# A change to a kernel

A Trainium2 kernel in raw Bass. Each change is traced through the code before it is run; then its result is given, and at the end why.

## The inputs

From the reference program:

~~~python
D_MODEL = 1024
BATCH = 1
SEQ = 512
DEPTH = 2
DEC_BATCH = 8
DEC_SEQ = 1
PAST_LEN = 4096
PAGE_SIZE = 128
ML_HEADS = 4
ML_DH = 128
ML_W = ML_HEADS * ML_DH
GLA_HEADS = 4
GLA_DK = 64
GLA_DV = 128
GLA_KW = GLA_HEADS * GLA_DK
GLA_VW = GLA_HEADS * GLA_DV
GLA_RANK = 16
GLA_TAU = 16.0
POOL_GROUPS = 4
POOL_GDIM = 128
POOL_W = POOL_GROUPS * POOL_GDIM
POOL_WINDOWS = (2, 4, 8, 16)
POOL_BUF = 15
N_BRANCH = 3
CHUNK = 64
D_FF = 2816
N_EXPERTS = 8
TOP_K = 2
D_FF_EXPERT = 1408
N_DENSE = (DEPTH + 1) // 2
N_MOE = DEPTH // 2
EPS = 1e-6
NEG = -1e30
IN_SPLITS = (ML_W, ML_W, ML_W, ML_HEADS, ML_HEADS, ML_W,
             GLA_KW, GLA_KW, GLA_VW, GLA_RANK, GLA_VW,
             POOL_W, N_BRANCH * D_MODEL)
D_IN = sum(IN_SPLITS)
kernel_name = 'hybrid_mlstm_gla_pool_decoder_step'
~~~

The reference program's inputs, by name, type and shape:

~~~text
x_prompt: float32 [1, 512, 1024]
x_sample: float32 [8, 1, 1024]
state_mlstm_C: float32 [2, 8, 4, 128, 128]
state_mlstm_n: float32 [2, 8, 4, 128]
state_mlstm_m: float32 [2, 8, 4]
state_gla_S: float32 [2, 8, 4, 64, 128]
state_pool_buf: float32 [2, 8, 15, 512]
norm1_g: float32 [2, 1024]
w_in: float32 [2, 1024, 7192]
mlstm_if_bias: float32 [2, 2, 4]
mlstm_norm_g: float32 [2, 512]
gla_gate_w: float32 [2, 16, 256]
gla_gate_b: float32 [2, 256]
gla_norm_g: float32 [2, 512]
pool_w: float32 [2, 4, 128, 128]
pool_scale: float32 [2, 512]
w_branch: float32 [2, 3, 512, 1024]
w_out: float32 [2, 1024, 1024]
norm2_g: float32 [2, 1024]
ffn_wg: float32 [1, 1024, 2816]
ffn_wu: float32 [1, 1024, 2816]
ffn_wd: float32 [1, 2816, 1024]
router_w: float32 [1, 1024, 8]
moe_wg: float32 [1, 8, 1024, 1408]
moe_wu: float32 [1, 8, 1024, 1408]
moe_wd: float32 [1, 8, 1408, 1024]
final_norm_g: float32 [1024]
~~~

## The kernel

This version passes the check below. Parts that the changes do not touch are left out, as marked.

~~~python
from contextlib import ExitStack
import numpy as np
import concourse.bass as bass
from concourse import mybir
F32 = mybir.dt.float32
F32R = mybir.dt.float32r
ALU = mybir.AluOpType
ACT = mybir.ActivationFunctionType
AX = mybir.AxisListType
P = 128
DEPTH = 2
D = 1024
KT = D // P
NP_TOK, NS_TOK = 512, 8
# ... lines 15 to 22 left out
E = 8
NJ = 16
FE_TILES = 1408 // P
CAP = 160
WIDE = 192
# ... lines 28 to 44 left out
ROUTER = LAYER1 + S_MIX
MOE0 = ROUTER + 1
# ... lines 47 to 62 left out
C_ID, C_ONE, C_NEG, C_KEEP, C_SEL, C_INV, C_IOTA = 0, 128, 256, 384, 512, 1024, 1088
C_PART = C_IOTA + WIDE
C_TIE, C_EPS, C_HM = C_PART + 2 * NJ, C_PART + 2 * NJ + 64, C_PART + 2 * NJ + 65
# ... lines 66 to 69 left out
        self.sem, self.end, n = sem, {}, 0
# ... lines 71 to 74 left out
    def after(self, name, rep=0):
        return rep * self.total + self.end[name]
# ... lines 77 to 80 left out
    before = sum(place(m) == place(n) for m in range(n + 1))
# ... lines 82 to 95 left out
def decoder(nc, slabs, x_in, vectors, if_bias, gate_w, pool_w, consts, ml_m0, ml_n0, ml_C0,
# ... lines 97 to 99 left out
    def sb(name, shape, dt=F32, where=ctx):
        return where.enter_context(nc.sbuf_tensor(name, shape, dt))
    def sem(name):
        return ctx.enter_context(nc.semaphore(name))
    ps = ctx.enter_context(nc.psum_tensor("ps", [P, 8, 512], F32))
# ... lines 105 to 120 left out
    ones = con[:, C_ONE:C_ONE + P]
    neg_mask = con[:, C_NEG:C_NEG + P]
    keep_mask = con[:, C_KEEP:C_KEEP + P]
    select = con[0:H, C_SEL:C_SEL + H * P].rearrange("k (r c) -> k r c", c=P)
    inv_count = con[:, C_INV:C_INV + 64].rearrange("p (g t) -> p g t", t=16)
    iota = con[:, C_IOTA:C_IOTA + WIDE]
    part_index = con[:, C_PART:C_PART + 2 * NJ].rearrange("p (j a) -> p j a", a=2)
    tie = con[:, C_TIE:C_TIE + 64].rearrange("p (e j) -> p e j", j=8)
    eps = con[:, C_EPS:C_EPS + 1]
# ... lines 130 to 165 left out
    S = sb("S", [P, 2, P], where=gla_a)
# ... lines 167 to 228 left out
    moe = ExitStack()
    second = sb("second", [P, 5, D], where=moe)
# ... lines 231 to 235 left out
    xt = sb("xt", [P, 5, D], where=moe)
    yt = sb("yt", [P, 2, D], where=moe)
    hg = sb("hg", [P, KT, 2 * CAP], F32R, where=moe)
    rs_col = sb("rs_col", [P, 5], where=moe)
    lrow = sb("lrow", [E, T], where=moe)
# ... lines 241 to 246 stand in the diff
    red = sb("red", [P, 5], where=moe)
    passes = sb("passes", [P, E], where=moe)
    ends = sb("ends", [P, E], where=moe)
    slot_base = sb("slot_base", [P, E], where=moe)
    slot = sb("slot", [P, 5, E], where=moe)
# ... lines 252 to 263 left out
    gsum = sb("gsum", [P, CAP], where=moe)
    usum = sb("usum", [P, CAP], where=moe)
    msig = sb("msig", [P, CAP], where=moe)
    ma = sb("ma", [P, 2, CAP], where=moe)
    ma_parts = sb("ma_parts", [P, 2, 2 * CAP], F32R, where=moe)
# ... lines 269 to 278 left out
    rs_steps, rs_col_steps = sem("rs_steps"), sem("rs_col_steps")
    mixed_hi_ready, mixed_lo_ready = sem("mixed_hi_ready"), sem("mixed_lo_ready")
    small_scaled = sem("small_scaled")
    gain_diag_ready, gain_row_ps, gain_row_ready = sem("gain_diag"), sem("gain_row_ps"), sem("gain_row")
# ... lines 283 to 288 left out
        sem(n) for n in ("st_S", "st_C", "st_nm", "st_Cs", "st_ns", "st_Ss", "st_pu", "st_y", "st_keep"))
    g = Steps(sem("gla"), loga_pe=1, y=2, abs=2, exp=1, ln=1, loga=1, scan=8, diff=8, clip=1, e=5,
              qk=11, turn=TT, copy=TT, turnk=TT, copyk=TT + 1)
    gc = Steps(sem("gla_chunk"), att=1, mask=1, sin=2, o=1, ocopy=1, su=4, ns=2)
    dg = Steps(sem("gla_decode"), scaled=2, add=1, o=1, oc=1)
    ones_beside = sem("ones_beside")
    rows = Steps(sem("rows"), gates=2, abs=2, exp=1, ln=1, logf=1, b=1, a=1, M=1, m=2, enm=1,
                 inter=1, smax=1, sdiff=3, sexp=1, turn=1, turned=5)
    ml = Steps(sem("mlstm"), turn=1, copies=2, dm=1, exps=7, scol=1, sc01=1, p01=2, sc23=1, p23=2,
               vw=1, out=1, cst=2, absd=1, maxd=1, rec=1,
               scaled=TT, back=1, h=1)
# ... lines 300 to 316 left out
    sig_ready, act_hi, act_lo = sem("sig_ready"), sem("act_hi"), sem("act_lo")
    rt = Steps(sem("routing"), logits=1, turn=1, lt=2, cmp=2, tie=1, rank=1, sum=1, picks=3, mask=1,
               counted=1, pass1=1, pass2=1, pass3=1, ends=1, first=1, base=1, slot=1, prod=1, sumslot=1,
               index=1, past=1, expert=1, tables=3)
# ... lines 321 to 327 stand in the diff
    hg_hi_ready, hg_lo_ready = sem("hg_hi_ready"), sem("hg_lo_ready")
    m_sum, m_sig, m_gate, m_up, m_act = (sem(n) for n in ("m_sum", "m_sig", "m_gate", "m_up", "m_act"))
    table_loaded, lt_cleared = sem("table_loaded"), sem("lt_cleared")
    m_hi, m_lo = sem("m_hi"), sem("m_lo")
# ... lines 332 to 350 left out
        at = N_GATES * l + k
# ... lines 352 to 374 left out
    def hg_part(b, lo):
        return hg[:, 4 * b:4 * b + 4, CAP * lo:CAP * lo + P].rearrange("p (b a) c -> p b a c", a=2)
    def out_sums():
        return ps[:, 6:8, 0:2 * (P + 1)].rearrange("p a (b c) -> p a b c", c=P + 1)[:, :, :, P]
    def gathered_rest():
        return ps[:, 2:4, P:2 * P].rearrange("p a (b c) -> p a b c", c=REST)
    def hg_rest(lo):
        return hg[:, :, CAP * lo + P:CAP * (lo + 1)].rearrange("p (b a) c -> p a b c", a=2)
# ... lines 383 to 389 stand in the diff
        return gain_row[0:tile_rows(i), P * i:P * i + tile_rows(i)]
    def gain_of(r):
        return vec[:, r // 2, (V_N1, V_N2)[r % 2]:][:, 0:KT]
    def halves(ap):
# ... lines 394 to 399 left out
    def _(sp):
# ... lines 401 to 410 left out
        for i in range(2):
            half = slice(i * KT // 2, (i + 1) * KT // 2)
# ... lines 413 to 425 left out
        sp.wait_ge(rt.sem, rt.after("tables"))
# ... lines 427 to 444 left out
    def _(pool):
# ... lines 446 to 450 left out
        def pool_average(l, gi):
            w, tt_op = WINDOWS[gi], nc.gpsimd.tensor_tensor
            src, shift = br[:, 8 + gi, 0:NP_TOK], 1
            for level in range(gi + 1):
                to = pa[:, level % 2]
# ... lines 456 to 472 left out
        for l in range(DEPTH):
# ... lines 474 to 498 left out
            pool.wait_ge(rows.sem, rows.after("turned", l))
# ... lines 500 to 548 left out
            for k in range(N_GATES):
# ... lines 550 to 556 left out
                at, back = gate_back(l, k)
                pool.dma_start(gs[:, at], gates_kept[l, k]).then_inc(back[0], 16)
# ... lines 559 to 567 left out
        def load_rows(first):
            pool.dma_start(rows_in[:], slots[bass.ds(first, P)]).then_inc(rows_loaded, 16)
            for b in range(4):
                pool.dma_start(rest_in[REST * b:REST * (b + 1)],
                               slots[bass.ds(first + P, REST), D // 4 * b:D // 4 * (b + 1)]).then_inc(
                                   rows_loaded, 16)
        pool.wait_ge(rt.sem, rt.after("index"))
        nc.gpsimd.memset(rst[:], 0.0).then_inc(rst_cleared, 1)
        pool.dma_start(yt[0:1, 0, 0:64], consts[0:1, 0:64]).then_inc(y_stored, 16)
        for i in range(5):
            rws = slice(0, tile_rows(i))
            pool.wait_ge(h_rows_ready, i + 1)
            for k in range(2):
# ... lines 581 to 587 stand in the diff
            pool.wait_ge(y_main, j + 2)
            pool.dma_start(slots[bass.ds(j * CAP, P)], yt[:, 0]).then_inc(landed, 16)
            pool.wait_ge(y_added, j + 2)
            pool.dma_start(slots[bass.ds(j * CAP + P, REST)], yt[0:REST, 1]).then_inc(landed, 16)
        def rows_back(to, k, i, landed):
            rws = slice(0, tile_rows(i))
            pool.indirect_dma_start(to[rws, i], None, slots,
                                    bass.IndirectOffsetOnAxis(ap=order[rws, k, i:i + 1], axis=0)).then_inc(
                                        landed[i], 16)
        with pool.Fori(0, last) as j:
            pool.wait_ge(gathered, j * 2 + 2)
            load_rows(j * CAP + CAP)
            store_y(j, y_stored)
        pool.wait_ge(gathered, last * 2 + 2)
        load_rows(last * CAP + CAP)
# ... lines 603 to 612 left out
        for i in range(5):
            rows_back(second, 1, i, second_in)
    @block.scalar
    def _(act):
        def split_hi(n, j=0):
            act.wait_ge(arrived[place(n)], arrivals(n, j))
            if n >= SPL:
                act.wait_ge(slab_done, j * turn(n) + (n - SPL + 1))
            nc.scalar.activation(w_hi[:, n % SPL], raw[:, place(n)], ACT.Copy).then_inc(hi_ready, 1)
        def out_done(n):
            act.wait_ge(slab_done, n + 1)
        def gained_hi(r, kk, ready):
            act.wait_ge(*ready)
            nc.scalar.activation(h_hi[:, kk], x[:, kk], ACT.Copy,
                                 scale=gain_of(r)[:, kk:kk + 1]).then_inc(h_hi_ready, 1)
# ... lines 628 to 632 left out
        def norm(r):
            act.wait_ge(ssq_ready, r + 1)
            nc.scalar.activation(halves(rs[:, 0]), ps[:, 4:6, 0:HALF], ACT.Ln, bias=eps,
                                 scale=1.0 / D).then_inc(rs_steps, 1)
            act.wait_ge(rs_steps, 2 * r + 1)
            nc.scalar.activation(rs[:, 0], rs[:, 0], ACT.Exp, scale=-0.5).then_inc(rs_steps, 1)
# ... lines 639 to 652 left out
        def gla(l):
# ... lines 654 to 659 left out
            nc.scalar.activation(dec[:], dec[:], ACT.Exp, scale=-1.0).then_inc(g.sem, 1)
            act.wait_ge(rows.sem, rows.after("abs", l))
            nc.scalar.activation(row_M[:], row_M[:], ACT.Exp, scale=-1.0).then_inc(rows.sem, 1)
            act.wait_ge(g.sem, g.after("exp", l))
            nc.scalar.activation(dec[:], dec[:], ACT.Ln, bias=1.0).then_inc(g.sem, 1)
            fill(2)
            act.wait_ge(rows.sem, rows.after("exp", l))
            nc.scalar.activation(row_M[:], row_M[:], ACT.Ln, bias=1.0).then_inc(rows.sem, 1)
# ... lines 668 to 671 left out
            nc.scalar.activation(ge[:, 0], mid, ACT.Exp, scale=1.0 / 16).then_inc(g.sem, 1)
            nc.scalar.activation(ge[:, 1], end, ACT.Exp, scale=1.0 / 16).then_inc(g.sem, 1)
            nc.scalar.activation(ea[:], la[:, :, NP_TOK:T], ACT.Exp, scale=1.0 / 16).then_inc(g.sem, 1)
            act.wait_ge(g.sem, g.after("clip", l) + 3)
            nc.scalar.activation(dec[:, :, 0:NP_TOK], la[:, :, 0:NP_TOK], ACT.Exp,
                                 scale=1.0 / 16).then_inc(g.sem, 1)
            act.wait_ge(g.sem, g.after("clip", l) + 4)
            nc.scalar.activation(la[:, :, 0:NP_TOK], la[:, :, 0:NP_TOK], ACT.Exp,
                                 scale=-1.0 / 16).then_inc(g.sem, 1)
            fill(2)
            for tt in range(TT):
                act.wait_ge(g.sem, g.after("turn", l))
                nc.scalar.activation(gvt[:, tt], ps[:, 4 + tt], ACT.Copy).then_inc(g.sem, 1)
            fill(1)
            act.wait_ge(g.sem, g.after("turnk", l))
            nc.scalar.activation(gv8[:], ps[0:NS_TOK, 4:8, 256:256 + P], ACT.Copy).then_inc(g.sem, 1)
            for tt in range(TT):
                act.wait_ge(g.sem, g.after("turnk", l))
                nc.scalar.activation(gkt[:, tt], ps[:, 4 + tt, 0:256], ACT.Copy).then_inc(g.sem, 1)
            fill(1)
            for tt in range(TT):
# ... lines 693 to 695 left out
                nc.scalar.activation(br[:, 4:8, token_tile(tt)],
                                     ps[:, 6, :].rearrange("p (h t) -> p h t", t=P),
                                     ACT.Copy).then_inc(gc.sem, 1)
                if tt == 2:
                    act.wait_ge(rows.sem, rows.after("m", l))
                    nc.scalar.activation(row_f[:, 0:NP_TOK], row_b[:, 0:NP_TOK], ACT.Exp,
                                         scale=-1.0).then_inc(rows.sem, 1)
# ... lines 703 to 705 left out
        def mlstm(l):
            act.wait_ge(rows.sem, rows.after("sdiff", l))
            nc.scalar.activation(w3[:], w3[:], ACT.Exp).then_inc(rows.sem, 1)
            fill(4)
            for h in range(H):
# ... lines 711 to 713 left out
                nc.scalar.activation(kt[:], ps[:, 4].rearrange("p (a d) -> p a d", d=P),
                                     ACT.Copy).then_inc(ml.sem, 1)
# ... lines 716 to 725 left out
                nc.scalar.activation(C_t[:, h], ps[:, 5, 0:P], ACT.Copy).then_inc(ml.sem, 1)
                nc.scalar.activation(n_row[:, h * P:(h + 1) * P], ps[0:1, 5, P:2 * P],
                                     ACT.Copy).then_inc(ml.sem, 1)
# ... lines 729 to 731 left out
                for tt in range(TT):
                    c = (P + 1) * (tt % 2)
                    nc.scalar.activation(out_rows[:, tt], ps[:, 6 + tt // 2, c:c + P], ACT.Copy,
                                         scale=den[:, tt:tt + 1]).then_inc(ml.sem, 1)
# ... lines 736 to 741 left out
        def pool_out(l, gi):
            act.wait_ge(po.sem, po.after(f"mm{gi}", l))
            act.wait_ge(st_pu, 16 * (l + 1))
            nc.scalar.activation(halves(br[:, 8 + gi]), ps[:, 4:6, 0:HALF], ACT.Copy,
                                 scale=vec[:, l, V_PS + gi:V_PS + gi + 1]).then_inc(po.sem, 1)
        def head_norm(l):
            act.wait_ge(ds.sem, ds.after("h", H * l + H - 1))
            for t in range(9):
# ... lines 750 to 759 left out
                if t > 0:
                    b, i = (t - 1) % 2, 8 * l + t - 1
                    act.wait_ge(hn_ssq, i + 1)
                    nc.scalar.activation(halves(mixed[:, t - 1]), ps[:, 4 + 2 * b:6 + 2 * b, 0:HALF],
                                         ACT.Ln, bias=eps, scale=1.0 / P).then_inc(hn_ln, 1)
            act.wait_ge(hn_ln, 8 * (l + 1))
            for t in range(0, 8, 2):
                nc.scalar.activation(mixed[:, t:t + 2], mixed[:, t:t + 2], ACT.Exp,
                                     scale=-0.5).then_inc(hn_rs, 1)
# ... lines 769 to 777 left out
        def gate_sigmoid(l, k):
            at, back = gate_back(l, k)
            act.wait_ge(*back)
            if H <= k < 2 * H:
                to = mixed[:, k - H]
            else:
                to = gs[:, at]
            nc.scalar.activation(to, gs[:, at], ACT.Sigmoid).then_inc(gate_sig, 1)
        def gates(l):
            for k in range(AHEAD):
                gate_sigmoid(l, k)
            for j in range(2 * H):
# ... lines 790 to 795 left out
                nc.scalar.activation(br_hi[:, j], br[:, j], ACT.Copy).then_inc(br_hi_ready, 1)
                gate_sigmoid(l, j + AHEAD)
        def merge(l, nb, ob):
            def mixed_high(mp):
                act.wait_ge(mix_steps, 16 * l + 4 * (mp + 1))
                for kk in (2 * mp, 2 * mp + 1):
                    nc.scalar.activation(mixed_hi[:, kk], mixed[:, kk], ACT.Copy).then_inc(
# ... lines 803 to 812 left out
            for m in range(KT):
                split_hi(nb + S_OUT + m + 2)
# ... lines 815 to 818 left out
                if l == 1 and m == 2:
                    act.wait_ge(gain_row_ps, 1)
                    nc.scalar.activation(gain_row[:].rearrange("p (a d) -> p a d", a=2), ps[:, 6:8],
                                         ACT.Copy).then_inc(gain_row_ready, 1)
        def hidden_tiles(nf, of, j, tiles):
            for t in range(tiles):
                split_hi(nf + 2 * t + 2, j)
                act.wait_ge(act_scaled, j * FF_TILES + (t + 1))
                nc.scalar.activation(sig[:], af[:, t % 2], ACT.Sigmoid).then_inc(sig_ready, 1)
                split_hi(nf + 2 * t + 3, j)
                act.wait_ge(*evac(of + 2 * t + 1, j))
                nc.scalar.activation(hidden(a_hi, j, t), af[:, t % 2], ACT.Copy).then_inc(act_hi, 1)
        def feed_forward(nf, of):
            norm(1)
            with act.Fori(0, FF_TURNS) as j:
                hidden_tiles(nf, of, j, FF_TILES)
            hidden_tiles(nf, of, FF_TURNS, FF_REST)
            m = 0
            for s in range(F_TILES):
                split_hi(nf + S_DOWN + s + 2)
                while m < KT and (F_TILES * (m + 1) - 1) // 8 == s:
                    gained_hi(2, m, evac(of + O_DOWN + m))
                    square(2, m)
                    m += 1
        def gathered_hi(p, b):
            act.wait_ge(gathered, p * 2 + (2 - b))
# ... lines 845 to 870 stand in the diff
            s0, f0 = MOE0, j * FE_TILES
            last = FE_TILES - 1
            for f in range(FE_TILES):
# ... lines 874 to 879 stand in the diff
                if f == 0:
                    act.wait_ge(table_loaded, j + 1)
                nc.scalar.activation(msig[:], gsum[:], ACT.Sigmoid).then_inc(m_sig, 1)
                if f > 1:
                    split_hi(s0 + gate_slab(f) + 3, j)
                if f == 0:
                    split_hi(s0 + down_slab(0), j)
                elif f < last:
                    split_hi(s0 + down_slab(f - 1) + 2, j)
                act.wait_ge(m_act, f0 + (f + 1))
                nc.scalar.activation(ma_parts[:, f % 2, 0:CAP], ma[:, f % 2], ACT.Copy).then_inc(m_hi, 1)
                if f == 0:
                    split_hi(s0 + down_slab(0) + 1, j)
            split_hi(s0 + down_slab(last - 1) + 2, j)
            gathered_hi(j + 1, 1)
            gathered_hi(j + 1, 0)
            split_hi(s0 + down_slab(last) + 2, j)
            split_hi(s0 + 2, j + 1)
# ... lines 898 to 900 left out
            nc.scalar.activation(yt[0:REST, 1].rearrange("p (a d) -> p a d", a=2), ps[0:REST, 6:8],
                                 ACT.Copy).then_inc(y_copied, 1)
        def last_norm():
            for i in range(5):
                rws = slice(0, tile_rows(i))
                act.wait_ge(both_added, i + 1)
                nc.scalar.activation(rows_in[rws], xt[rws, i], ACT.Square,
                                     accum_out=ssq[rws, i:i + 1]).then_inc(fin_sq, 1)
                act.wait_ge(fin_sq, i + 1)
                nc.scalar.activation(rst[rws, i:i + 1], ssq[rws, i:i + 1], ACT.Sqrt, bias=eps[rws],
                                     scale=1.0 / D).then_inc(fin_root, 1)
        fills = [0, 0]
        act.wait_ge(vectors_in, 16)
        split_hi(0)
        for kk in range(KT):
            gained_hi(0, kk, (x_in_half[kk // 4], 16))
        split_hi(1)
        act.wait_ge(loaded, 32)
        for kk in range(KT):
            square(0, kk)
        for l in range(DEPTH):
# ... lines 922 to 929 left out
            if l == 0:
                feed_forward(S_MIX, O_MIX)
            else:
# ... lines 933 to 940 stand in the diff
        last_norm()
    @block.vector
    def _(dve):
        tt_op = nc.vector.tensor_tensor
        ts_op = nc.vector.tensor_scalar
        stt_op = nc.vector.scalar_tensor_tensor
        def split_lo(n, j=0):
            dve.wait_ge(hi_ready, j * turn(n) + (n + 1))
            tt_op(w_lo[:, n % SPL], raw[:, place(n)], w_hi[:, n % SPL].bitcast(F32),
                  ALU.subtract).then_inc(lo_ready, 1)
        def out_done(n):
            dve.wait_ge(slab_done, n + 1)
        def gained_lo(r, kk):
            dve.wait_ge(h_hi_ready, 8 * r + kk + 1)
            stt_op(h_lo[:, kk], x[:, kk], gain_of(r)[:, kk:kk + 1], h_hi[:, kk].bitcast(F32), ALU.mult,
                   ALU.subtract).then_inc(h_lo_ready, 1)
# ... lines 957 to 964 left out
        def inputs(l, nb, ob):
            for i in range(Z_Q):
# ... lines 967 to 980 left out
                for first, last, buf, at, scale in ((Z_GK, Z_GQ, gk, 0, None), (Z_GQ, Z_GV, gq, 0, DK ** -0.5),
                                                    (Z_GV, Z_Q, gv, 0, None)):
                    if first <= i < last:
                        to = halves(buf[:, at + i - first])
# ... lines 985 to 1221 left out
        def fill_out(l, i):
# ... lines 1223 to 1226 left out
            to, root = halves(sq[:, gate % 2] if gate >= 0 else qkvu(i)), halves(rs[:, 0])
# ... lines 1228 to 1232 left out
        def gates(l):
# ... lines 1234 to 1241 left out
            for k in range(2 * H):
                dve.wait_ge(hn_rs, 4 * l + k // 2 + 1)
                gain = vec[:, l, V_ML + k:V_ML + k + 1]
                stt_op(br[:, k], br[:, k], gain, mixed[:, k], ALU.mult, ALU.mult).then_inc(hn_n, 1)
# ... lines 1246 to 1262 left out
        def branch_lo(l, t):
            dve.wait_ge(br_hi_ready, 12 * l + (t + H) % (3 * H) + 1)
            tt_op(br_lo[:, t], br[:, t], br_hi[:, t].bitcast(F32), ALU.subtract).then_inc(br_lo_ready, 1)
        def branch_outs(l, mp, s, i):
# ... lines 1267 to 1278 left out
            to = gt[:] if s else mixed[:, 2 * mp + i]
            tt_op(halves(to), out_ps(o), halves(gs[:, at]), ALU.mult).then_inc(emptied[o % 2], 1)
# ... lines 1281 to 1284 left out
        def merge(l, nb, ob):
# ... lines 1286 to 1295 left out
            for m in range(KT):
# ... lines 1297 to 1303 left out
                if l == 1 and m == 0:
                    tt_op(rows_in[:].rearrange("p (a d) -> p a d", a=KT),
                          ident.unsqueeze(1).to_broadcast([P, KT, P]),
                          gain_of(3).unsqueeze(2).to_broadcast([P, KT, P]), ALU.mult).then_inc(
# ... lines 1308 to 1310 left out
        def mixed_low(l, mp):
            for kk in (2 * mp, 2 * mp + 1):
                dve.wait_ge(mixed_hi_ready, 8 * l + kk + 1)
                tt_op(mixed_lo[:, kk], mixed[:, kk], mixed_hi[:, kk].bitcast(F32),
                      ALU.subtract).then_inc(mixed_lo_ready, 1)
        def hidden_tiles(nf, of, j, tiles):
            for t in range(tiles):
# ... lines 1318 to 1332 left out
                tt_op(hidden(a_lo, j, t), af[:, t % 2], hidden(a_hi, j, t).bitcast(F32),
                      ALU.subtract).then_inc(act_lo, 1)
# ... lines 1335 to 1354 left out
        def gathered_lo(p, b):
            dve.wait_ge(hg_hi_ready, p * 3 + (2 if b else 3))
            tt_op(hg_part(b, 1), gathered_ps(b), hg_part(b, 0).bitcast(F32),
                  ALU.subtract).then_inc(hg_lo_ready, 1)
            if b:
                tt_op(hg_rest(1), gathered_rest(), hg_rest(0).bitcast(F32),
                      ALU.subtract).then_inc(hg_lo_ready, 1)
        def routing():
            split_lo(ROUTER + 2)
            nc.vector.memset(rs_col[:], 1.0).then_inc(lt_cleared, 1)
            at = lambda name, more=0: dve.wait_ge(rt.sem, rt.after(name) + more)
            inc = lambda ins: ins.then_inc(rt.sem, 1)
# ... lines 1367 to 1378 left out
            inc(tt_op(rk4[1], other, own, ALU.is_equal))
# ... lines 1380 to 1384 left out
            inc(nc.vector.tensor_reduce(rank[:].rearrange("p t e -> p (t e)"), rk[:, 0], AX.X, ALU.add))
            at("sum")
            inc(ts_op(sel_t[:], rank[:], 2.0, None, ALU.is_lt))
            inc(ts_op(pick[:, 0], rank[:], 0.0, None, ALU.is_equal))
# ... lines 1389 to 1399 stand in the diff
            inc(stt_op(passes[:], n, float(2 * CAP), passes[:], ALU.is_gt, ALU.add))
            at("pass2")
            inc(stt_op(passes[:], n, float(3 * CAP), passes[:], ALU.is_gt, ALU.add))
            at("pass3")
            inc(nc.vector.tensor_tensor_scan(ends[:], passes[:], passes[:], 0.0, ALU.add, ALU.bypass))
            at("ends")
            inc(tt_op(slot_base[:], ends[:], passes[:], ALU.subtract))
            at("first")
            inc(ts_op(slot_base[:], slot_base[:], float(CAP), -1.0, ALU.mult, ALU.add))
            at("base")
            inc(tt_op(slot[:], ps[:, 4, 64:64 + 5 * E].rearrange("p (t e) -> p t e", e=E),
                      slot_base[:].unsqueeze(1).to_broadcast([P, 5, E]), ALU.add))
            at("slot")
            inc(tt_op(picked[:], pick[:], slot[:].unsqueeze(1).to_broadcast([P, 2, 5, E]), ALU.mult))
            at("prod")
# ... lines 1415 to 1422 stand in the diff
            inc(nc.vector.tensor_reduce(expert[:], past[:], AX.X, ALU.add))
            at("expert")
# ... lines 1425 to 1434 stand in the diff
            at = lambda name: dve.wait_ge(wt.sem, wt.after(name))
            inc = lambda ins: ins.then_inc(wt.sem, 1)
            inc(tt_op(lt[:], lt[:], rs_col[:].unsqueeze(2).to_broadcast([P, 5, E]), ALU.mult))
# ... lines 1438 to 1441 left out
            inc(tt_op(comb[:], lt[:], wide, ALU.subtract))
# ... lines 1443 to 1445 left out
            inc(nc.vector.reciprocal(red[:], red[:]))
# ... lines 1447 to 1455 left out
            inc(nc.vector.reciprocal(red[:], red[:]))
# ... lines 1457 to 1472 left out
        def expert_pass(j):
            s0, f0 = MOE0, j * FE_TILES
            last = FE_TILES - 1
            for f in range(FE_TILES):
# ... lines 1477 to 1485 left out
                tt_op(ma[:, f % 2], gsum[:], msig[:], ALU.mult).then_inc(m_gate, 1)
# ... lines 1487 to 1505 left out
            gathered_lo(j + 1, 1)
            gathered_lo(j + 1, 0)
# ... lines 1508 to 1515 left out
        def lo_of_act(f, f0):
            dve.wait_ge(m_hi, f0 + (f + 1))
            for cols, lo_at in ((slice(0, P), CAP + REST), (slice(P, CAP), CAP)):
                tt_op(ma_parts[:, f % 2, lo_at:lo_at + cols.stop - cols.start], ma[:, f % 2, cols],
                      ma_parts[:, f % 2, cols].bitcast(F32), ALU.subtract).then_inc(m_lo, 1)
        def last_norm():
            for i in range(5):
# ... lines 1523 to 1529 stand in the diff
                if i < 5:
                    rws = slice(0, tile_rows(i))
                    dve.wait_ge(second_in[i], 16)
                    dve.wait_ge(low_added, i + 1)
                    stt_op(xt[rws, i], second[rws, i], share[rws, 1, i:i + 1], xt[rws, i], ALU.mult,
                           ALU.add).then_inc(both_added, 1)
                if 1 <= i < 6:
                    rws = slice(0, tile_rows(i - 1))
                    dve.wait_ge(fin_root, i)
                    nc.vector.reciprocal(rst[rws, i - 1:i], rst[rws, i - 1:i]).then_inc(fin_rs, 1)
                    dve.wait_ge(fin_rs, i)
                    ts_op(root_diag(i - 1), ident[rws, rws], rst[rws, i - 1:i], None, ALU.mult).then_inc(
                        fin_scaled, 1)
                if i > 2:
                    rws = tile_rows(i - 3)
# ... lines 1545 to 1553 left out
        for kk in range(KT):
            gained_lo(0, kk)
        split_lo(1)
        for kk in range(KT):
            add_square(0, kk)
        dve.wait_ge(loaded, 32)
        for l in range(DEPTH):
# ... lines 1561 to 1572 left out
                feed_forward(S_MIX, O_MIX)
            else:
                routing()
                passes_dve = dve.value_load(jt[:, NJ:NJ + 1], min_val=E, max_val=PASSES)
# ... lines 1577 to 1584 stand in the diff
        last_norm()
    @block.tensor
    def _(pe):
        mm = nc.tensor.matmul
        def exact(out, a, b, start=True, stop=True):
            return mm(out, a, b, start=start, stop=stop, skip_group_check=True)
        def tile_product(out, slot, tile, in_hi, in_lo, kk, first, last):
            for wgt_part, in_part, ends in ((w_hi, in_hi, 0), (w_hi, in_lo, 0), (w_lo, in_hi, 1)):
                for hf in range(2):
                    ins = mm(out[:, hf], wgt_part[:, slot, tile], in_part[:, kk, HALF * hf:HALF * (hf + 1)],
# ... lines 1595 to 1601 left out
        def slab_to_out(n, o, in_hi, in_lo, ready=None, j=0, squares_at=None):
            slab_ready(n, j)
            out_free(o, j)
            for kk in range(KT):
                if ready is not None:
                    pe.wait_ge(ready[0], 8 * ready[1] + kk + 1)
# ... lines 1608 to 1679 left out
        def mlstm(l):
# ... lines 1681 to 1701 left out
            pe.wait_ge(rows.sem, rows.after("turned", l))
            pe.wait_ge(st_Ss, 32 * (l + 1))
            for h in range(H):
# ... lines 1705 to 1714 left out
                exact(ps[:, 6], select[:, h], row_M[:, 0:NP_TOK]).then_inc(ml.sem, 1)
# ... lines 1716 to 1779 left out
        def merge(l, nb, ob):
# ... lines 1781 to 1792 left out
            for m in range(KT):
                slab_to_out(nb + S_OUT + m, ob + O_OUT + m, mixed_hi, mixed_lo,
                            None if m else (mixed_lo_ready, l))
                if l == 1 and m == 1:
                    pe.wait_ge(gain_diag_ready, 1)
                    for hf in range(2):
                        ins = exact(ps[:, 6 + hf], ones, rows_in[:, 512 * hf:512 * (hf + 1)])
                    ins.then_inc(gain_row_ps, 1)
        def feed_forward(nf, of):
            for i in range(FF_TURN):
                slab_to_out(nf + i, of + i, h_hi, h_lo, None if i else (h_lo_ready, 1), 0, None if i else 1)
            with pe.Fori(1, FF_TURNS) as j:
                for i in range(FF_TURN):
                    slab_to_out(nf + i, of + i, h_hi, h_lo, None, j)
            for i in range(2 * FF_REST):
                slab_to_out(nf + i, of + i, h_hi, h_lo, None, FF_TURNS)
            pe.wait_ge(act_lo, F_TILES - 1)
            for s in range(F_TILES):
                n = nf + S_DOWN + s
                slab_ready(n)
                for tile in range(8):
                    m, f = divmod(8 * s + tile, F_TILES)
                    o = of + O_DOWN + m
                    if f == 0:
                        out_free(o)
                    if m == 0 and f == F_TILES - 1:
                        pe.wait_ge(act_lo, F_TILES)
                    ins = tile_product(out_ps(o), n % SPL, tile, a_hi, a_lo, f, f == 0, f == F_TILES - 1)
# ... lines 1821 to 1827 stand in the diff
                ins = nc.tensor.transpose(ps[:, m // 2, 256 * (m % 2):256 * (m % 2) + P],
                                          rows_in[:, m * P:(m + 1) * P], ident)
            ins.then_inc(gathered, 1)
        def turn_tile(i, of, turned):
            rws = tile_rows(i)
            for kk in range(KT):
                ins = nc.tensor.transpose(ps[0:rws, pair(i) + kk // 4, P * (kk % 4):P * (kk % 4 + 1)],
                                          of[:, kk, P * i:P * i + rws], ident)
            ins.then_inc(turned, 1)
        def routing():
            slab_to_out(ROUTER, O_ROUTER, h_hi, h_lo, (h_lo_ready, 3))
            token_squares()
            at = lambda name: pe.wait_ge(rt.sem, rt.after(name))
            at("logits")
            for i in range(5):
                rws = P if i < 4 else NS_TOK
# ... lines 1844 to 1864 stand in the diff
            s0, f0 = MOE0, j * FE_TILES
            def gate_or_up(f, i):
                s = gate_slab(f) + i
                slab_ready_of(j, s)
                out = ps[:, 2 * (f % 2) + i]
                if s == 0:
                    pe.wait_ge(hg_lo_ready, j * 3 + 3)
                for kk in range(KT):
                    mm(out[:, 0:2 * CAP], w_hi[:, (s0 + s) % SPL, kk], hg[:, kk], start=kk == 0,
                       stop=False, skip_group_check=True)
                    ins = mm(out[:, 0:CAP], w_lo[:, (s0 + s) % SPL, kk], hg[:, kk, 0:CAP],
                             start=False, stop=kk == KT - 1, skip_group_check=True)
                ins.then_inc(slab_done, 1)
            def down(f):
# ... lines 1879 to 1882 left out
                for a, (at, w) in enumerate(((0, w_hi), (0, w_lo), (CAP + REST, w_hi))):
# ... lines 1884 to 1888 left out
                for a, w in enumerate((w_hi, w_lo)):
                    for hf_ in range(2):
                        ins = mm(ps[0:2 * REST, 6 + hf_], parts[:, P:CAP + REST],
# ... lines 1892 to 1894 left out
            for f in range(FE_TILES):
# ... lines 1896 to 1899 left out
                if f == FE_TILES - 1:
                    pe.wait_ge(m_act, f0 + (FE_TILES - 1))
                    gather(j + 1, 1)
# ... lines 1903 to 1907 left out
            gather(j + 1, 0)
            down(FE_TILES - 1)
        fills = [0, 0]
        for l in range(DEPTH):
# ... lines 1912 to 1923 left out
            fill(2 * N_FILL - fills[0])
            merge(l, nb, ob)
            if l == 0:
# ... lines 1927 to 1937 stand in the diff
            rws = tile_rows(i)
            pe.wait_ge(fin_scaled, i + 1)
            if i == 4:
                pe.wait_ge(fin_out, 1)
            for kk in range(KT):
                ins = exact(ps[:, tail_pair(i) + kk // 4, P * (kk % 4):P * (kk % 4) + rws],
                            xt[0:rws, i, P * kk:P * (kk + 1)], root_diag(i))
# ... lines 1945 to 1947 left out
    kk, m = w.shape
# ... lines 1949 to 1951 left out
def _slabs(a):
# ... lines 1953 to 1955 left out
    for l in range(DEPTH):
# ... lines 1957 to 1961 left out
        for start, tiles in ((gk, 2), (gq, 2), (gv, 4), (mq, 4), (mk, 4), (mv, 4), (pu, 4), (mo, 4), (go, 4)):
            out += _columns(w, range(start, start + tiles * P, P))
# ... lines 1964 to 2061 left out
~~~

## The check

Each version is built for the chip and then run in the instruction-level simulator with its race detector on. The run must end, and the outputs must be finite and agree with the reference within bounds. A version can fail by a data race, a semaphore race, a deadlock, NaN or inf, wrong values, a read of memory that it has not written, or a refusal by the build. The simulator fills memory that was never written with NaN and refuses most reads of bytes that still belong to an earlier tile.

## Change 1, to the kernel above

~~~diff
--- before.py
+++ after.py
@@ -241,6 +241,8 @@
     lt = sb("lt", [P, 5, E], where=moe)
     rk = sb("rk", [P, 2, 5 * E, E], where=moe)
     rank = sb("rank", [P, 5, E], where=moe)
+    first_at = sb("first_at", [P, 5], where=moe)
+    first_root = sb("first_root", [P, 5], where=moe)
     sel_t = sb("sel_t", [P, 5, E], where=moe)
     pick = sb("pick", [P, 2, 5, E], where=moe)
     comb = sb("comb", [P, 5, E], where=moe)
@@ -321,7 +323,10 @@
     wt = Steps(sem("shares"), norm=1, mx=1, sub=1, exp=1, tot=1, rtot=1, prob=1, mine=1, p2=1, two=1, rtwo=1,
                share=1, masks=6, parts=2, ordered=1)
     h_rows_ready = sem("h_rows_ready")
-    x_turned, x_rows_ready = sem("x_turned"), sem("x_rows_ready")
+    x_turned, x_rows_ready, x_rows_by_dve = sem("x_turned"), sem("x_rows_ready"), sem("x_rows_by_dve")
+    sqrt_table, root_ready, totals_ready = sem("sqrt_table"), sem("root_ready"), sem("totals_ready")
+    first_weighed, first_found, chosen_ready = sem("first_weighed"), sem("first_found"), sem("chosen_ready")
+    first_gathered, first_hi, first_lo = sem("first_gathered"), sem("first_hi"), sem("first_lo")
     zeros_ready, slots_zeroed = sem("zeros_ready"), sem("slots_zeroed")
     dispatched, rows_loaded = sem("dispatched"), sem("rows_loaded")
     gathered = sem("gathered")
@@ -383,7 +388,19 @@
     def tile_rows(i):
         return P if i < 4 else NS_TOK
     def pair(i):
-        return 6 if i % 2 == 0 else 2
+        return (6, 0, 2, 6, 0)[i]
+    def chosen(i):
+        return second[0:tile_rows(i), i, 0:CAP]
+    def first_gathered_ps(kk):
+        return ps[:, (0, 1, 2, 3, 6, 7, 4, 5)[kk], 0:CAP]
+    def first_gathered_at(kk):
+        return (first_gathered, kk + 1) if kk < KT - 2 else (gathered, kk - KT + 3)
+    def first_hi_at(kk):
+        return (first_hi, kk + 1) if kk < KT - 3 else (hg_hi_ready, kk - KT + 4)
+    def first_lo_at(kk):
+        return first_lo if kk < KT - 3 else hg_lo_ready
+    def x_rows_at(i):
+        return (x_rows_by_dve, 1) if i == 3 else (x_rows_ready, min(i, 3) + 1)
     def tail_pair(i):
         return (6, 2, 4, 0)[i % 4]
     def root_diag(i):
@@ -581,7 +598,6 @@
                 pool.indirect_dma_start(slots, bass.IndirectOffsetOnAxis(ap=index[rws, k, i:i + 1], axis=0),
                                         first[rws, i], None).then_inc(dispatched, 16)
         pool.wait_ge(dispatched, 160)
-        load_rows(0)
         pool.wait_ge(rt.sem, rt.after("tables"))
         last = pool.value_load(jt[:, NJ + 1:NJ + 2], min_val=E - 1, max_val=PASSES - 1)
         def store_y(j, landed):
@@ -845,26 +861,26 @@
             nc.scalar.activation(hg_part(b, 0), gathered_ps(b), ACT.Copy).then_inc(hg_hi_ready, 1)
             if b:
                 nc.scalar.activation(hg_rest(0), gathered_rest(), ACT.Copy).then_inc(hg_hi_ready, 1)
-        def turned(i, to, of, ready):
+        def x_rows(i):
             rws = tile_rows(i)
-            act.wait_ge(of, i + 1)
-            nc.scalar.activation(to[0:rws, i].rearrange("p (a d) -> p a d", a=2),
-                                 ps[0:rws, pair(i):pair(i) + 2], ACT.Copy).then_inc(ready, 1)
+            act.wait_ge(x_turned, i + 1)
+            nc.scalar.activation(xt[0:rws, i].rearrange("p (a d) -> p a d", a=2),
+                                 ps[0:rws, pair(i):pair(i) + 2], ACT.Copy).then_inc(x_rows_ready, 1)
         def routing():
             split_hi(ROUTER + 2)
-            split_hi(MOE0 + 2)
+            nc.scalar.activation(msig[0:1, 0:1], eps[0:1], ACT.Sqrt).then_inc(sqrt_table, 1)
             act.wait_ge(ssq_ready, 4)
             act.wait_ge(lt_cleared, 1)
-            own_rows = ((slice(0, P), slice(0, 4)), (slice(0, NS_TOK), slice(4, 5)))
-            for rws, tiles in own_rows:
-                nc.scalar.activation(rs_col[rws, tiles], ps[rws, 3, tiles], ACT.Ln,
+            for rws, tiles in ((slice(0, P), slice(0, 4)), (slice(0, NS_TOK), slice(4, 5))):
+                nc.scalar.activation(rs_col[rws, tiles], ps[rws, 3, tiles], ACT.Sqrt,
                                      bias=eps[rws], scale=1.0 / D).then_inc(rs_col_steps, 1)
-            act.wait_ge(rs_col_steps, 2)
-            for rws, tiles in own_rows:
-                nc.scalar.activation(rs_col[rws, tiles], rs_col[rws, tiles], ACT.Exp,
-                                     scale=-0.5).then_inc(rs_col_steps, 1)
-            for i in range(5):
-                turned(i, xt, x_turned, x_rows_ready)
+            for i in (0, 1, 2, 4):
+                x_rows(i)
+            split_hi(MOE0 + 2)
+            for kk in range(KT):
+                act.wait_ge(*first_gathered_at(kk))
+                nc.scalar.activation(hg[:, kk, 0:CAP], first_gathered_ps(kk), ACT.Copy,
+                                     scale=gain_of(3)[:, kk:kk + 1]).then_inc(first_hi_at(kk)[0], 1)
             act.wait_ge(wt.sem, wt.after("sub"))
             nc.scalar.activation(comb[:], comb[:], ACT.Exp).then_inc(wt.sem, 1)
         def expert_pass(j):
@@ -874,6 +890,7 @@
                 if f > 1:
                     split_hi(s0 + gate_slab(f) + 2, j)
                 elif f == 0:
+                    act.wait_ge(sqrt_table, 1)
                     nc.scalar.activation(msig[0:1, 0:1], eps[0:1], ACT.Sigmoid).then_inc(table_loaded, 1)
                     split_hi(s0 + gate_slab(f) + 3, j)
                 act.wait_ge(m_sum, f0 + (f + 1))
@@ -933,8 +950,6 @@
                 routing()
                 act.wait_ge(rt.sem, rt.after("tables"))
                 passes_act = act.value_load(jt[:, NJ:NJ + 1], min_val=E, max_val=PASSES)
-                gathered_hi(0, 1)
-                gathered_hi(0, 0)
                 with act.Fori(0, passes_act) as j:
                     expert_pass(j)
                 nc.scalar.activation(msig[0:1, 0:1], eps[0:1], ACT.Sqrt).then_inc(tail_table, 1)
@@ -1389,11 +1404,23 @@
             inc(ts_op(pick[:, 1], rank[:], 1.0, None, ALU.is_equal))
             at("picks")
             inc(ts_op(sel_t[:, 4], sel_t[:, 4], keep_mask[:, NS_TOK - 1:NS_TOK], None, ALU.mult))
-            dve.wait_ge(gain_row_ready, 1)
-            dve.wait_ge(rs_col_steps, 4)
-            h_row(0)
-            h_row(1)
+            dve.wait_ge(rs_col_steps, 2)
+            nc.vector.reciprocal(rs_col[:], rs_col[:]).then_inc(root_ready, 1)
+            dve.wait_ge(root_ready, 1)
+            tt_op(first_root[:], sel_t[:, :, 0], rs_col[:], ALU.mult).then_inc(first_weighed, 1)
+            dve.wait_ge(x_turned, 4)
+            nc.vector.tensor_copy(xt[:, 3].rearrange("p (a d) -> p a d", a=2),
+                                  ps[:, pair(3):pair(3) + 2]).then_inc(x_rows_by_dve, 1)
             at("counted")
+            nc.vector.tensor_copy(first_at[:], ps[:, 4, 64:64 + 5 * E].rearrange(
+                "p (t e) -> p t e", e=E)[:, :, 0]).then_inc(first_found, 1)
+            dve.wait_ge(first_found, 1)
+            dve.wait_ge(first_weighed, 1)
+            for i in range(5):
+                rws = slice(0, tile_rows(i))
+                ts_op(chosen(i), iota[rws, 1:CAP + 1], first_at[rws, i:i + 1], first_root[rws, i:i + 1],
+                      ALU.is_equal, ALU.mult).then_inc(chosen_ready, 1)
+            dve.wait_ge(totals_ready, 1)
             n = ps[:, 5, 0:E]
             inc(ts_op(passes[:], n, float(CAP), 1.0, ALU.is_gt, ALU.add))
             at("pass1")
@@ -1415,8 +1442,6 @@
             inc(nc.vector.tensor_reduce(index_f[:], picked[:], AX.X, ALU.add))
             at("sumslot")
             inc(nc.vector.tensor_copy(index[:], index_f[:]))
-            for i in range(2, 5):
-                h_row(i)
             inc(tt_op(past[:], iota[0:1, 0:NJ].unsqueeze(2).to_broadcast([1, NJ, E]),
                       ends[0:1].unsqueeze(1).to_broadcast([1, NJ, E]), ALU.is_ge))
             at("past")
@@ -1425,10 +1450,17 @@
             inc(ts_op(jt[:, 0:NJ], expert[:], float(E - 1), float(S_JOB), ALU.min, ALU.mult))
             inc(nc.vector.tensor_copy(jt[:, NJ:NJ + 1], ends[0:1, E - 1:E]))
             inc(ts_op(jt[:, NJ + 1:NJ + 2], ends[0:1, E - 1:E], -1.0, None, ALU.add))
+            dve.wait_ge(gain_row_ready, 1)
+            for kk in range(KT):
+                if kk < 5:
+                    h_row(kk)
+                dve.wait_ge(*first_hi_at(kk))
+                stt_op(hg[:, kk, CAP:2 * CAP], first_gathered_ps(kk), gain_of(3)[:, kk:kk + 1],
+                       hg[:, kk, 0:CAP].bitcast(F32), ALU.mult, ALU.subtract).then_inc(first_lo_at(kk), 1)
             at("tables")
         def h_row(i):
             rws = slice(0, tile_rows(i))
-            dve.wait_ge(x_rows_ready, i + 1)
+            dve.wait_ge(*x_rows_at(i))
             stt_op(first[rws, i], xt[rws, i], rs_col[rws, i:i + 1], gain_row[rws], ALU.mult,
                    ALU.mult).then_inc(h_rows_ready, 1)
         def shares():
@@ -1523,7 +1555,7 @@
                 rws = slice(0, tile_rows(i))
                 dve.wait_ge(first_in[i], 16)
                 if i == 0:
-                    dve.wait_ge(x_rows_ready, 5)
+                    dve.wait_ge(x_rows_ready, 4)
                 stt_op(xt[rws, i], first[rws, i], share[rws, 0, i:i + 1], xt[rws, i], ALU.mult,
                        ALU.add).then_inc(low_added, 1)
             for i in range(8):
@@ -1577,8 +1609,6 @@
                 shares()
                 nc.vector.memset(rank[:], 0.0).then_inc(y_main, 1)
                 nc.vector.memset(yt[0:REST, 1], 0.0).then_inc(y_copied, 1)
-                gathered_lo(0, 1)
-                gathered_lo(0, 0)
                 with dve.Fori(0, passes_dve) as j:
                     expert_pass(j)
                 add_rest(passes_dve + 1)
@@ -1821,7 +1851,7 @@
                 ins.then_inc(slab_done, 1)
         def gather(p, b):
             if b:
-                pe.wait_ge(rows_loaded, p * 80 + 80)
+                pe.wait_ge(rows_loaded, p * 80)
                 for c in range(2):
                     nc.tensor.transpose(ps[:, 2 + c, P:2 * P], rest_in[:, c * P:(c + 1) * P], ident)
             for m in range(4 * b, 4 * b + 4):
@@ -1844,21 +1874,39 @@
                 ins = nc.tensor.transpose(ps[0:rws, 4, E * i:E * (i + 1)], lrow[:, P * i:P * i + rws],
                                           ident[0:E, 0:E])
             ins.then_inc(rt.sem, 1)
+            def count_chosen():
+                at("mask")
+                sel = sel_t[:].rearrange("p t e -> p (t e)")
+                exact(ps[:, 4, 64:64 + 5 * E], keep_mask, sel, True, False)
+                for back in range(1, 5):
+                    ins = exact(ps[:, 4, 64 + E * back:64 + 5 * E], ones, sel[:, 0:E * (5 - back)], False,
+                                back == 4)
+                ins.then_inc(rt.sem, 1)
+                for t in range(5):
+                    ins = exact(ps[:, 5, 0:E], ones, sel[:, E * t:E * (t + 1)], t == 0, t == 4)
+                ins.then_inc(totals_ready, 1)
             for i in range(5):
-                if i == 1:
+                if i == 2:
                     pe.wait_ge(rs_col_steps, 2)
-                if i >= 2:
-                    pe.wait_ge(x_rows_ready, i - 1)
+                if i == 3:
+                    pe.wait_ge(x_rows_ready, 1)
+                if i == 4:
+                    count_chosen()
+                    pe.wait_ge(x_rows_ready, 2)
                 turn_tile(i, x, x_turned)
-                if i == 1:
-                    at("mask")
-                    sel = sel_t[:].rearrange("p t e -> p (t e)")
-                    exact(ps[:, 4, 64:64 + 5 * E], keep_mask, sel, True, False)
-                    for back in range(1, 5):
-                        exact(ps[:, 4, 64 + E * back:64 + 5 * E], ones, sel[:, 0:E * (5 - back)], False, back == 4)
-                    for t in range(5):
-                        ins = exact(ps[:, 5, 0:E], ones, sel[:, E * t:E * (t + 1)], t == 0, t == 4)
-                    ins.then_inc(rt.sem, 1)
+        def gather_first():
+            pe.wait_ge(x_rows_ready, 4)
+            pe.wait_ge(x_rows_by_dve, 1)
+            for kk in range(KT):
+                if kk == KT - 2:
+                    pe.wait_ge(rt.sem, rt.after("slot"))
+                for i in range(5):
+                    rws = tile_rows(i)
+                    if kk == 0:
+                        pe.wait_ge(chosen_ready, i + 1)
+                    ins = exact(first_gathered_ps(kk), xt[0:rws, i, kk * P:(kk + 1) * P], chosen(i),
+                                i == 0, i == 4)
+                ins.then_inc(first_gathered_at(kk)[0], 1)
         def slab_ready_of(j, i):
             pe.wait_ge(*split_whole(MOE0 + i, j))
         def expert_pass(j):
@@ -1927,11 +1975,9 @@
                 feed_forward(S_MIX, O_MIX)
             else:
                 routing()
+                gather_first()
                 pe.wait_ge(rt.sem, rt.after("tables"))
                 passes_pe = pe.value_load(jt[:, NJ:NJ + 1], min_val=E, max_val=PASSES)
-                pe.wait_ge(x_rows_ready, 5)
-                gather(0, 1)
-                gather(0, 0)
                 with pe.Fori(0, passes_pe) as j:
                     expert_pass(j)
         for i in range(5):
~~~

### Trace

1. Hunks in order.
- Buffers: `first_at`, `first_root`, each [P,5] F32, 20 bytes per partition.
- Semaphores: nine new ones for the first gather.
- Helpers: `pair` becomes (6,0,2,6,0). `chosen(i)` lies in `second`. `first_gathered_ps` uses banks 0,1,2,3,6,7,4,5. The `_at` helpers map kk (in `x_rows_at` the tile i) to semaphores.
- Pool: `load_rows(0)` goes.
- ACT: Sqrt replaces Ln/Exp on `rs_col`; `x_rows` for tiles 0,1,2,4; `split_hi(MOE0 + 2)` moves later; eight scaled copies write `hg` hi; `gathered_hi(0, ...)` goes; a `sqrt_table` wait is added.
- DVE: reciprocal, `first_root`, copy of tile 3, `first_at`, five `chosen`; `h_row` moves into a loop with the `hg` lo writes; `gathered_lo(0, ...)` goes.
- PE: `rows_loaded` waits drop by 80; `count_chosen` splits counts from totals; `gather_first` replaces `gather(0, ...)`.

2. Do counts entering the expert loop stay the same? `first_gathered_at` gives `first_gathered` 1..6 for kk 0..5, then `gathered` 1 and 2 for kk 6 and 7. The removed gathers also added 2. `first_hi_at` gives `first_hi` 1..5 for kk 0..4 and `hg_hi_ready` 1,2,3 for kk 5..7; lo is alike. So `pe.wait_ge(hg_lo_ready, j * 3 + 3)` at j=0 needs 3 and gets the kk=7 write. At j=1 it needs 6, from `gathered_lo(1, ...)`. All agree.

3. Does `rows_loaded` still pair? Pool issues `load_rows(j * CAP + CAP)` after `gathered >= j*2+2`; five DMAs of 16 make 80. `gather(1, 1)` waits 80 and a middle `gather(p, 1)` waits `p * 80`. The final load after the Fori serves p = last+1. The same number of passes is covered. Pool's first load of `rows_in` follows `gathered` 2, which PE raises after its gain-diagonal matmuls on `rows_in`. `dispatched, 160` still precedes every read of `slots`.

4. Is job 0 always expert 0 with slots 0..159? `passes` starts as (n > CAP) + 1.0, so at least 1; `ends[0]` is at least 1 and the first job is expert 0. Its base is 0*CAP - 1, so slot = inclusive count - 1. `chosen` compares `iota[rws, 1:CAP + 1]` with the count, so column c matches count c+1, provided `iota` counts 0,1,2 (its fill is left out); 161 columns fit in WIDE = 192. A token not selected shares a count but its `first_root` is sel*rs = 0. Unfilled slots have all-zero columns, as a zeroed slot would give. One nonzero term per column makes the product x*rs.

5. Scaling: is `rs_col` still 1/sqrt? Sqrt with bias eps and scale 1/D, then `reciprocal` after `rs_col_steps` 2. Partitions 8 to 127 of tile 4 keep the 1.0 of the memset, and its reciprocal is 1.0. `hg` hi = gain*ps rounded to F32R and lo = ps*gain - hi, in columns 0:160 and 160:320, as `hg_part` and `hg_rest` lay them. Finite and consistent.

6. PSUM during the turns. Tile 0 takes banks 6,7; tile 1 takes 0,1; tile 2 takes 2,3 after `rs_col_steps` 2, which closes ACT's read of bank 3. Tile 3 takes 6,7 after `x_rows_ready` 1 (tile 0 read). Tile 4 takes 0,1 after `x_rows_ready` 2. Could tile 1 overwrite router output in banks 0,1? `at("logits")` precedes the turns on PE, and bank 3 receives the token squares before that wait, which points to the router pair being 0,1; its copy to `lrow` is then complete. The bank arithmetic of `out_ps` itself is left out.

7. Banks 4 and 5: counts go to bank 4 columns 64:104, inc `rt.sem`; totals to bank 5, inc `totals_ready`. DVE reads bank 4 after `counted` while PE writes bank 5: different banks. `n` is read only after `totals_ready` 1. Gather kk=6,7 rewrites banks 4,5 after `rt.after("slot")`; the `slot` op is the last reader of bank 4 and follows pass1..pass3 on bank 5, each waited. `first_at`'s read is waited through `first_found`.

8. Gather banks: `x_rows_ready` 4 covers tiles 0,1,2,4 and `x_rows_by_dve` covers banks 6,7. ACT reads bank kk after its own count; DVE reads it after `first_hi_at(kk)`, so no two engines share a bank. The matmul has lhsT [rws,128], rhs [rws,160], F32, bases 0; 160 columns fit one bank.

9. Deadlock by hand. PE: tiles 0,1,2,3, then `mask`, tile 4. DVE: `mask` first, then `rs_col_steps` 2, then `x_turned` 4 (tile 3), then `counted`. ACT: sqrt, tiles 0,1,2, then tile 4 at `x_turned` 5. `min(4,3)+1` = 4 matches ACT's fourth copy. Tile 3 needs only ACT's tile 0; `count_chosen` needs only DVE's mask. Gather needs `chosen_ready` 1..5, then `slot`; both lie before DVE's `hg` loop. ACT's `wt.after("sub")` comes after its last `hg` hi. No cycle among printed lines.

10. Can the moved `split_hi(MOE0 + 2)` close one? ACT now reaches it after `x_turned` 5, hence after DVE's `mask`. If DVE's matching `split_lo(MOE0 + 2)` stood before `mask`, DVE would wait for ACT, ACT for PE, PE for DVE. Its place falls in left-out lines; the printed tail after `mask` has none. Nothing shown puts it early.

11. DVE read after write. `first_root` reads `sel_t[:, 4]`, written by the mask op with no `at("mask")` between. The reciprocal and `dve.wait_ge(root_ready, 1)` stand between, and VectorE is a strict FIFO whose semaphore fires on completion; the Trainium skill's VectorE page says one intervening op removes the stale read. Likewise nobody waits on `first_lo`, but `hg_lo_ready` 3 comes from the last of eight DVE writes in that queue. `h_row` reads `rs_col` after `root_ready`, `gain_row` after `gain_row_ready`, `xt[3]` after `x_rows_by_dve`.

12. Operand rules and aliasing. `ts_op` for `chosen` has two F32 pointer scalars, all in partitions from 0: legal, since the VectorE page asks one dtype. ACT copy with a pointer scale is used by `gained_hi`. `second` is later written by `rows_back` after the loop, long after `gather_first`. `msig` is written by the early Sqrt and rewritten after `act.wait_ge(sqrt_table, 1)`. Which older buffers `msig`, `second` and `hg` overlay is left out; their earlier readers cannot be traced here.

13. Pool and tables. `index` increments before `past`; `h_row` 0..4 run in the loop before kk 0..4, so `h_rows_ready` reaches 5 and dispatch goes on. `jt` is written before the loop, so `tables` reaches its three increments. `last_norm` waits `x_rows_ready` 4, the new total.

14. Weighing: the printed lines balance in counts, banks and values. The riskiest new access is gather kk=6 into bank 4 beside DVE's reads, closed by `pe.wait_ge(rt.sem, rt.after("slot"))`. Remaining doubt lies in the unseen `split_lo(MOE0 + 2)` and in overlaid buffers. The forecast is a pass.

Verdict before the run: it passes the check (chance of passing: 73 in 100).

### Result

The version passed the check. It also gave the right result on a Trainium2 chip.

## Why change 1 passed

A near version failed with a data race:

~~~text
PsumBankConflict: PSUM bank conflict (core 0): Activation READ(ps) and the earlier PE WRITE(ps) both use PSUM bank 0, partitions 0-31, and nothing orders them: the earlier instruction is PE instruction #11267 and engine Activation is only synchronized with PE instructions through #11263.
Prior Instruction I-17747 :  PE Matmult out=[dt.float32@ps_set+160:[[4096, 128], [1, 160]]] in=[dt.float32@second_set+3072:[[5120, 128], [1, 160]], dt.float32@xt_set+3200:[[5120, 128], [1, 128]]] start_tensor_calc=False stop_tensor_calc=False tile_size=(128, 128) tile_position=(0, 0) 
[cut]
~~~

From that version to this one:

~~~diff
--- before.py
+++ after.py
@@ -393,5 +393,5 @@
         return second[0:tile_rows(i), i, 0:CAP]
     def first_gathered_ps(kk):
-        return ps[:, kk // 2, CAP * (kk % 2):CAP * (kk % 2 + 1)]
+        return ps[:, (0, 1, 2, 3, 6, 7, 4, 5)[kk], 0:CAP]
     def first_gathered_at(kk):
         return (first_gathered, kk + 1) if kk < KT - 2 else (gathered, kk - KT + 3)
@@ -1899,4 +1899,6 @@
             pe.wait_ge(x_rows_by_dve, 1)
             for kk in range(KT):
+                if kk == KT - 2:
+                    pe.wait_ge(rt.sem, rt.after("slot"))
                 for i in range(5):
                     rws = tile_rows(i)
~~~

The easiest place to break is the pipeline in which PE gathers block kk+1 while ACT, and then DVE, read block kk. The line that keeps it right is `return ps[:, (0, 1, 2, 3, 6, 7, 4, 5)[kk], 0:CAP]`: eight blocks in eight different banks.

The near version used `kk // 2`, so kk 0 and kk 1 shared bank 0, at columns 0:160 and 160:320. Its message names a PE write at `ps_set+160`, 160 wide. `second_set+3072` is 3 × 1024, so i = 3; `xt_set+3200` is 3 × 1024 + 128, so kk = 1. ACT was synchronized only through #11263; four instructions on is #11267, which fits #11263 ending kk = 0. ACT was therefore likely copying kk = 0, which the message does not say outright.

The rule comes from the message and the Trainium skill's PSUM page: two engines conflict over a bank and 32-partition quadrant, disjoint columns included.

The new map puts kk 6 and 7 in banks 4 and 5, which hold counts and totals. `pe.wait_ge(rt.sem, rt.after("slot"))` keeps those writes behind DVE's last reads. Omitting that wait was not run. Bank 0 is next written by the expert pass, after `hg_lo_ready` reaches 3.

The trace in hindsight. The forecast was right. Step 8 decided it: each block has its own bank, and readers wait for that block's count. Step 7 closed banks 4 and 5.

False: step 1, "nine new ones". Ten new semaphores are named: `x_rows_by_dve`, `sqrt_table`, `root_ready`, `totals_ready`, `first_weighed`, `first_found`, `chosen_ready`, `first_gathered`, `first_hi`, `first_lo`.

Steps 4, 6, 10 and 12 leaned on left-out lines: the fill of `iota`, the router's banks, the place of `split_lo(MOE0 + 2)`, and what `second`, `hg` and `msig` overlay. The simulator pass shows that none of these broke this run, and the chip run gave the right result; the unseen lines themselves remain unread.

To carry over. When a change pipelines matmul blocks through PSUM while another engine drains earlier blocks, check that a block being written and one being read never share a bank and quadrant, even at disjoint columns. Then check that each reused bank waits for its previous readers.
